# A change to a kernel

A Trainium2 kernel in Tile. Each change is traced through the code before it is run; then its result is given, and at the end why.

## The inputs

From the reference program:

~~~python
D_MODEL = 1024
BATCH = 1
SEQ = 512
DEPTH = 1
N_MEM = 256
GM_GROUPS = 4
GM_DIM = 128
GM_CHUNK = 128
GM_WIDTH = GM_GROUPS * GM_DIM
DN_HEADS = 4
DN_DK = 128
DN_DV = 128
DN_CHUNK = 64
CONV_W = 4
DN_QK = DN_HEADS * DN_DK
DN_V = DN_HEADS * DN_DV
MIX_WIDTH = GM_WIDTH + DN_V
D_FF = 4 * D_MODEL
XA_HEADS = 4
XA_DIM = D_MODEL // XA_HEADS
EPS = 1e-6
IN_SIZES = (GM_WIDTH, GM_WIDTH, DN_QK, DN_QK, DN_V, DN_V, DN_HEADS, DN_HEADS)
D_IN = 2 * GM_WIDTH + 2 * DN_QK + 2 * DN_V + 2 * DN_HEADS
PLE_DIM = 256
ML_HEADS = 4
ML_DQK = 128
ML_DV = 256
ML_CONV = 4
ML_CHUNK = 64
SW_Q_HEADS = 16
SW_KV_HEADS = 4
SW_HEAD_DIM = 64
SW_WINDOW = 128
D_FF_2 = 4 * D_MODEL
ML_QK_W = ML_HEADS * ML_DQK
ML_V_W = ML_HEADS * ML_DV
SW_Q_W = SW_Q_HEADS * SW_HEAD_DIM
SW_KV_W = SW_KV_HEADS * SW_HEAD_DIM
SPLIT_SIZES = (2 * ML_QK_W, ML_V_W, ML_V_W, 2 * ML_HEADS, SW_Q_W, SW_KV_W, SW_KV_W, D_MODEL, D_MODEL)
N_IN = sum(SPLIT_SIZES)
_drawn_inputs = setup_inputs
def setup_inputs(seed=0):
    out = dict(first_inputs(seed))
    for name, value in second_inputs(seed + 1).items():
        if name != "x":
            out[name + "_2"] = value
    return out
def setup_inputs(seed=0):
    import zlib
    import numpy as np
    out = dict(_drawn_inputs(seed))
    spreads = {}
    factors = {'norm_mix': 2.988,
     'gm_ln_g': 8.0,
     'gm_ln_b': 8.0,
     'gm_bs': 6.104,
     'dn_onorm': 6.638,
     'norm_xa': 8.0,
     'norm_mem': 8.0,
     'norm_ffn': 10.263,
     'mlstm_norm_g_2': 4.117,
     'sinks_2': 8.0,
     'norm_ple_g_2': 27.26}
    for name, (base, spread) in spreads.items():
        noise = np.random.default_rng([zlib.crc32(name.encode()), seed]).standard_normal(out[name].shape)
        drawn = base * np.exp(spread * noise) if base else spread * noise
        out[name] = __import__('jax').numpy.asarray(drawn.astype(out[name].dtype))
    for name, factor in factors.items():
        out[name] = (out[name] * factor).astype(out[name].dtype)
    return out
~~~

## The kernel

This version passes the check below. Parts that the changes do not touch are left out, as marked.

~~~python
import math
from contextlib import ExitStack
import numpy as np
import concourse.bass as bass
import concourse.tile as tile
from concourse import mybir
F32 = mybir.dt.float32
F32R = mybir.dt.float32r
I32 = mybir.dt.int32
AF = mybir.ActivationFunctionType
ALU = mybir.AluOpType
AX = mybir.AxisListType
PSUM = bass.MemoryType.PSUM
P = 128
KT = 8
T = 512
NB = 4
EPS = 1e-6
NEG = -1.0e30
GC = math.sqrt(2.0 / math.pi)
VEC8 = ["norm_mix", "norm_xa", "norm_mem", "norm_ffn", "norm_final", "norm_mix_g_2",
        "mlstm_norm_g_2", "norm_mlp_g_2", "norm_ple_g_2", "final_norm_g_2"]
VCOL = {n: 8 * i for i, n in enumerate(VEC8)}
C_CONV1 = 8 * len(VEC8)
C_CONV2 = C_CONV1 + 48
C_ONORM = C_CONV2 + 32
NVEC = C_ONORM + 1
ROWS = [("dn_a_log", 4), ("dn_dt_bias", 4), ("b_if_2", 8), ("sinks_2", 16)]
RCOL = {}
# ... lines 30 to 33 left out
NROW = _c
MASKS = ["ident", "upper", "slower", "bd16", "bd32", "m16", "m32", "prev", "cur"]
BMASKS = ["ident16", "half"]
# ... lines 37 to 50 left out
class Kern:
    def __init__(self, tc, ctx, D, out, dbg=None):
        self.tc, self.nc, self.ctx, self.D, self.out = tc, tc.nc, ctx, D, out
        self.dbg = dbg or {}
        self.const = ctx.enter_context(tc.tile_pool(name="const", bufs=1))
        self.wp = ctx.enter_context(tc.tile_pool(name="wp", bufs=3))
        self.sp = ctx.enter_context(tc.tile_pool(name="sp", bufs=1))
        self.tp = ctx.enter_context(tc.tile_pool(name="tp", bufs=2))
        self.pd = ctx.enter_context(tc.tile_pool(name="pd", bufs=3, space=PSUM))
        self.ps = ctx.enter_context(tc.tile_pool(name="ps", bufs=1, space=PSUM))
        self.n = 0
    def uid(self, s):
        self.n += 1
        return f"{s}_{self.n}"
    def dump(self, name, ap):
        if name in self.dbg:
            self.nc.sync.dma_start(self.dbg[name], ap)
    def slot(self, i, shape, dt=F32):
        return (self.sp if i < 9 else self.sp2).tile(shape, dt, tag=f"S{i}", name=self.uid(f"S{i}"))
    def t(self, pool, shape, tag, dt=F32, bufs=None):
        return pool.tile(shape, dt, tag=tag, name=self.uid(tag), bufs=bufs)
    def psd(self):
        return self.pd.tile([P, T], F32, tag="d", name=self.uid("psd"))
    def psc(self, tag, bufs=None):
        return self.pc.tile([P, T], F32, tag=tag, name=self.uid(tag), bufs=bufs)
    def psums(self):
        return self.tc.tile_pool(name=self.uid("pc"), bufs=2, space=PSUM)
    def pss(self):
        return self.ps.tile([P, T], F32, tag="s", name=self.uid("pss"))
    def pair(self, sl, dt=F32R):
        a, b = (self.slot(i, [P, 4, T], dt) for i in sl)
        return [a[:, k] for k in range(4)] + [b[:, k] for k in range(4)]
    def mask(self, n):
        return self.masks[:, MASKS.index(n), :]
    def maskb(self, n, b=4):
        i = MASKS.index(n)
        return self.masks[:, i:i + 1, :].broadcast_to([P, b, P])
    def bmask(self, n):
        i = BMASKS.index(n)
        return self.bmasks[:, i:i + 1, :]
    def vcol(self, name, k):
        c = VCOL[name] + k
        return self.vec[:, c:c + 1]
    def row(self, name, w):
        return self.rows[:, RCOL[name]:RCOL[name] + w]
    def setup(self):
        nc, D = self.nc, self.D
        self.x = self.const.tile([P, KT, T], F32, name="x_fm")
        self.vec = self.const.tile([P, NVEC], F32, name="vec")
        nc.scalar.dma_start(self.vec, D["vec"])
        self.w0 = self.wgran("w_in_u", 0)
        for k in range(KT):
            nc.scalar.dma_start(self.x[:, k], D["x"][:, k])
        self.rows = self.const.tile([P, NROW], F32, name="rows")
        nm = len(MASKS) * P
        mt = self.const.tile([P, nm + 32 * len(BMASKS)], F32, name="masks")
# ... lines 107 to 110 left out
        self.ones = self.const.tile([P, P], F32, name="ones")
        nc.vector.memset(self.ones, 1.0)
        for c in (VCOL["mlstm_norm_g_2"],):
            nc.vector.tensor_scalar(out=self.vec[:, c:c + 8], in0=self.vec[:, c:c + 8], scalar1=0.5, scalar2=None, op0=ALU.mult)
        c0, c1 = C_CONV1, C_CONV2 + 32
        nc.vector.tensor_scalar(out=self.vec[:, c0:c1], in0=self.vec[:, c0:c1], scalar1=0.5, scalar2=None, op0=ALU.mult)
    def rsqrt(self, pool, v, n, tag):
        nc = self.nc
        i = self.t(pool, [P, n], tag + "i", I32)
        y = self.t(pool, [P, n], tag + "y")
        t = self.t(pool, [P, n], tag + "t")
        nc.vector.tensor_scalar(out=i, in0=v.bitcast(I32), scalar1=1, scalar2=None, op0=ALU.logical_shift_right)
        nc.vector.tensor_scalar(out=y.bitcast(I32), in0=i, scalar1=-1, scalar2=0x5f3759df, op0=ALU.mult, op1=ALU.add)
        for _ in range(3):
            nc.vector.tensor_tensor(out=t, in0=y, in1=y, op=ALU.mult)
            nc.vector.scalar_tensor_tensor(out=t, in0=t, scalar=-0.5, in1=v, op0=ALU.mult, op1=ALU.mult)
            nc.vector.scalar_tensor_tensor(out=y, in0=t, scalar=1.5, in1=y, op0=ALU.add, op1=ALU.mult)
        return y
    def softplus(self, pool, z, n, tag):
        nc = self.nc
        m = lambda s: self.t(pool, [P, n], tag + s)
        e, s, w, a = m("e"), m("s"), m("w"), m("a")
        nc.vector.tensor_scalar(out=s, in0=z, scalar1=-1.0, scalar2=None, op0=ALU.mult)
# ... lines 134 to 146 left out
    def wload(self, src, kt, n):
        nc = self.nc
        raw = self.t(self.wp, [P, kt, n], "wr", bufs=2)
        nc.sync.dma_start(raw, src)
        hi = self.t(self.wp, [P, kt, n], "wh", F32R)
        lo = self.t(self.wp, [P, kt, n], "wl", F32R)
        nc.scalar.copy(hi, raw)
        nc.vector.tensor_tensor(out=lo, in0=raw, in1=hi.bitcast(F32), op=ALU.subtract)
        return hi, lo
    def wgran(self, name, g, n=256, nk=8):
        src = self.D[name]
        parts = [self.wload(src[g, h], 4, n) for h in range(nk // 4)]
        hi = [parts[k // 4][0][:, k % 4] for k in range(nk)]
        lo = [parts[k // 4][1][:, k % 4] for k in range(nk)]
        return hi, lo
    def mm3(self, ps, ah, al, bh, bl, first, last):
        mm = self.nc.tensor.matmul
        mm(ps, ah, bh, start=first, stop=False)
        mm(ps, ah, bl, start=False, stop=False)
        mm(ps, al, bh, start=False, stop=last)
    def proj_fm(self, w, xh, xl, tiles, evac, ncol=T, pool=None):
        wh, wl = w
        nk = len(xh)
        for j, o in enumerate(tiles):
            ps = self.psd()
            c = slice(j * P, (j + 1) * P)
            for k in range(nk):
                self.mm3(ps[:, :ncol], wh[k][:, c], wl[k][:, c], xh[k], xl[k], k == 0, k == nk - 1)
            evac(o, ps[:, :ncol])
    def proj_fm2(self, w, xh, xl, tiles, evac):
        wh, wl = w
        pss = [self.psd() for _ in tiles]
        nk = len(xh)
        for k in range(nk):
            for j, ps in enumerate(pss):
                c = slice(j * P, (j + 1) * P)
                self.mm3(ps, wh[k][:, c], wl[k][:, c], xh[k], xl[k], k == 0, k == nk - 1)
        for o, ps in zip(tiles, pss):
            evac(o, ps)
    def proj_tm(self, w, xh, xl, n, evac, ntt=NB):
        wh, wl = w
        nk = len(xh)
        for tt in range(ntt):
            ps = self.psd()
            c = slice(tt * P, (tt + 1) * P)
            for k in range(nk):
                self.mm3(ps[:, :n], xh[k][:, c], xl[k][:, c], wh[k][:, :n], wl[k][:, :n], k == 0, k == nk - 1)
            evac(tt, ps[:, :n])
    def split_sb(self, hi, lo, src, scale=None):
        nc = self.nc
        if scale is None:
            nc.scalar.copy(hi, src)
            nc.vector.tensor_tensor(out=lo, in0=src, in1=hi.bitcast(F32), op=ALU.subtract)
        else:
            nc.scalar.activation(hi, src, AF.Copy, scale=scale)
            nc.vector.scalar_tensor_tensor(out=lo, in0=src, scalar=scale, in1=hi.bitcast(F32), op0=ALU.mult, op1=ALU.subtract)
    def sq_acc(self, acc, src, k, scale=None, n=T):
        nc = self.nc
        kw = {} if scale is None else {"scale": scale}
        if k == 0:
            nc.scalar.activation(acc, src, AF.Square, **kw)
        else:
            sq = self.t(self.tp, [P, n], "sq")
            nc.scalar.activation(sq, src, AF.Square, **kw)
            nc.gpsimd.tensor_tensor(out=acc, in0=acc, in1=sq, op=ALU.add)
    def tok_rs(self, acc, tag, ntt=NB, eps=EPS, mul=None):
        nc = self.nc
        ps = self.pss()
        for b in range(ntt):
            nc.tensor.matmul(ps[:, b:b + 1], acc[:, b * P:(b + 1) * P], self.ones[:, 0:1], start=True, stop=True)
        v = self.t(self.tp, [P, ntt], tag + "v")
        nc.vector.tensor_scalar(out=v, in0=ps[:, :ntt], scalar1=1.0 / 1024, scalar2=eps, op0=ALU.mult, op1=ALU.add)
        return self.rsqrt(self.tp, v, ntt, tag)
    def tok_bc(self, rs, tag, ntt=NB, pool=None):
        nc = self.nc
        rb = self.t(self.tp, [P, ntt, P], "e1")
        nc.vector.tensor_copy(rb, rs.rearrange("p (b o) -> p b o", o=1).broadcast_to([P, ntt, P]))
        ps = self.pss()
        for b in range(ntt):
            nc.tensor.transpose(ps[:, b * P:(b + 1) * P], rb[:, b], self.mask("ident"))
        bc = self.t(self.tp, [P, ntt * P], "bc", bufs=1)
        nc.scalar.copy(bc, ps[:, :ntt * P])
        return bc
    def norm_tile(self, k, xh, xl, acc, gname):
        self.split_sb(xh[k], xl[k], self.x[:, k], self.vcol(gname, k))
        self.sq_acc(acc, self.x[:, k], k)
    def new_acc(self):
        return self.t(self.tp, [P, T], "acc", bufs=1)
    def conv_silu(self, ps, rs_bc, col, out):
        nc = self.nc
        xr = self.t(self.tp, [P, T], "e1")
        nc.vector.tensor_tensor(out=xr, in0=ps, in1=rs_bc, op=ALU.mult)
        c = self.t(self.tp, [P, T], "e2")
        w = lambda j: self.vec[:, col + j:col + j + 1]
        nc.scalar.activation(c, xr, AF.Copy, scale=w(3))
        for j in (2, 1, 0):
            s = 3 - j
            nc.vector.scalar_tensor_tensor(out=c[:, s:], in0=xr[:, :T - s], scalar=w(j), in1=c[:, s:], op0=ALU.mult, op1=ALU.add)
        th = self.t(self.tp, [P, T], "sq")
        nc.scalar.activation(th, c, AF.Tanh)
        nc.vector.scalar_tensor_tensor(out=out, in0=th, scalar=1.0, in1=c, op0=ALU.add, op1=ALU.mult)
    def gelu2(self, x, out, n):
        nc = self.nc
        a = self.t(self.tp, [P, n], "e2")
        nc.scalar.activation(a, x, AF.Square)
        nc.vector.tensor_scalar(out=a, in0=a, scalar1=0.044715, scalar2=1.0, op0=ALU.mult, op1=ALU.add)
        nc.vector.tensor_tensor(out=a, in0=a, in1=x, op=ALU.mult)
        nc.scalar.activation(a, a, AF.Tanh, scale=GC)
        nc.vector.scalar_tensor_tensor(out=out, in0=a, scalar=1.0, in1=x, op0=ALU.add, op1=ALU.mult)
    def mixer(self):
        nc, tc, D = self.nc, self.tc, self.D
        xh, xl = self.pair((0, 1)), self.pair((2, 3))
        acc = self.new_acc()
        for k in range(KT):
            self.norm_tile(k, xh, xl, acc, "norm_mix")
        rs = self.tok_rs(acc, "rs")
        bc = self.tok_bc(rs, "bc")
        with tc.tile_pool(name="mx", bufs=2) as mp, self.psums() as self.pc:
            self.mp = mp
            self.gm(xh, xl, rs, bc)
            self.deltanet(xh, xl, rs, bc)
    def gm(self, xh, xl, rs, bc):
        nc, mp = self.nc, self.mp
        gu = self.slot(4, [P, 4, T])
        gw = self.slot(8, [P, 4, T])
        wsT = gw[:, 3].rearrange("p (g t) -> p g t", g=4)
        nc.scalar.dma_start(wsT, self.D["gm_ws"])
        nc.gpsimd.tensor_tensor(out=wsT, in0=wsT, in1=self.maskb("upper"), op=ALU.mult)
        gr = gw[:, 0:3]
        nc.scalar.dma_start(gr, self.D["gm_rows"].broadcast_to([P, 3, T]))
        vs = self.slot(7, [P, NB, 4, P])
        vl = [vs[:, c] for c in range(NB)]
        def ev_u(o, ps):
            xr = self.t(self.tp, [P, T], "e1")
            nc.vector.tensor_tensor(out=xr, in0=ps, in1=bc, op=ALU.mult)
            self.gelu2(xr, gu[:, o], T)
        def ev_v(g2):
            def f(tt, ps):
                xr = self.t(self.tp, [P, 256], "e1")
                nc.scalar.activation(xr, ps, AF.Copy, scale=rs[:, tt:tt + 1])
                v = self.t(self.tp, [P, 2, P], "sq")
                self.gelu2(xr, v.rearrange("p a b -> p (a b)"), 256)
                st = self.t(mp, [P, 2, 6], "gs", bufs=1)
                ag = self.t(mp, [P, 2, 2], "gt")
                for i in range(2):
                    nc.vector.bn_stats(out=st[:, i], in_=v[:, i])
                    nc.vector.bn_aggr(out=ag[:, i], in_=st[:, i])
                ve = self.t(mp, [P, 2], "ge")
                nc.vector.tensor_scalar(out=ve, in0=ag[:, :, 1], scalar1=4.0 * EPS, scalar2=None, op0=ALU.add)
                r = self.rsqrt(mp, ve, 2, "gr")
                dst = vl[tt][:, 2 * g2:2 * g2 + 2]
                for i in range(2):
                    nc.vector.tensor_scalar(out=dst[:, i], in0=v[:, i], scalar1=ag[:, i, 0:1], scalar2=r[:, i:i + 1], op0=ALU.subtract, op1=ALU.mult)
                c = slice(g2 * 256, g2 * 256 + 256)
                d2 = vl[tt].rearrange("p a b -> p (a b)")[:, c]
                nc.gpsimd.tensor_tensor(out=d2, in0=d2, in1=gr[:, 0, c], op=ALU.mult)
                nc.gpsimd.tensor_tensor(out=d2, in0=d2, in1=gr[:, 1, c], op=ALU.add)
            return f
        self.proj_fm2(self.w0, xh, xl, (0, 1), ev_u)
        self.proj_fm(self.wgran("w_in_u", 1), xh, xl, (2, 3), ev_u)
        for g in range(2):
            self.proj_tm(self.wgran("w_in_gv", g), xh, xl, 256, ev_v(g))
        ya_h, ya_l = self.slot(5, [P, 4, T], F32R), self.slot(6, [P, 4, T], F32R)
        for c in range(NB):
            ps = self.pss()
            for g in range(4):
                nc.tensor.matmul(ps[:, g * P:(g + 1) * P], vl[c][:, g], wsT[:, g], start=True, stop=True)
            m = self.t(self.tp, [P, 4, P], "e1")
            cs = slice(c * P, (c + 1) * P)
            nc.vector.tensor_tensor(out=m, in0=ps.rearrange("p (g t) -> p g t", g=4), in1=gr[:, 2].rearrange("p (g t) -> p g t", g=4), op=ALU.add)
            nc.vector.scalar_tensor_tensor(out=m, in0=m, scalar=0.5, in1=gu[:, :, cs], op0=ALU.mult, op1=ALU.mult)
            self.split_sb(ya_h[:, :, cs], ya_l[:, :, cs], m)
        self.ya = ([ya_h[:, k] for k in range(4)], [ya_l[:, k] for k in range(4)])
    def add_res(self, o, ps):
        self.nc.vector.tensor_tensor(out=self.x[:, o], in0=ps, in1=self.x[:, o], op=ALU.add)
    def deltanet(self, xh, xl, rs, bc):
        nc, mp = self.nc, self.mp
        ba = self.t(mp, [P, NB, 8], "ba", bufs=1)
        def ev_gate(c0, n):
            def f(tt, ps):
                r = rs[:, tt:tt + 1]
                if c0 + n > T:
                    nc.vector.tensor_scalar(out=ba[:, tt], in0=ps[:, T - c0:n], scalar1=r, scalar2=None, op0=ALU.mult)
                m = min(n, T - c0)
                g = self.t(self.tp, [P, 260], "e1")[:, :m]
                th = self.t(self.tp, [P, 260], "sq")[:, :m]
                nc.vector.tensor_scalar(out=g, in0=ps[:, :m], scalar1=r, scalar2=0.5, op0=ALU.mult, op1=ALU.mult)
                nc.scalar.activation(th, g, AF.Tanh)
                nc.vector.scalar_tensor_tensor(out=gate[:, tt, c0:c0 + m], in0=th, scalar=1.0, in1=g, op0=ALU.add, op1=ALU.mult)
            return f
        for h in range(4):
            q, k = self.t(mp, [P, T], "dq"), self.t(mp, [P, T], "dk")
            def ev_qk(o, ps, h=h, q=q, k=k):
                self.conv_silu(ps, bc, C_CONV1 + 4 * (4 * o + h), (q, k)[o])
            self.proj_fm(self.wgran("w_in_qk", h), xh, xl, (0, 1), ev_qk)
            if h % 2 == 0:
                v2 = [self.t(mp, [P, T], "dv") for _ in range(2)]
                def ev_v(o, ps, h=h, v2=v2):
                    self.conv_silu(ps, bc, C_CONV1 + 4 * (8 + h + o), v2[o])
                self.proj_fm(self.wgran("w_in_v", h // 2), xh, xl, (0, 1), ev_v)
            if h == 0:
                gate = self.slot(7, [P, NB, T])
                self.proj_tm(self.wgran("w_in_gate", 1, 260), xh, xl, 260, ev_gate(260, 260))
                pr = self.dn_prep(ba)
                self.proj_tm(self.wgran("w_in_gate", 0, 260), xh, xl, 260, ev_gate(0, 260))
                yb_h, yb_l = self.slot(4, [P, 4, T], F32R), self.slot(8, [P, 4, T], F32R)
            self.dn_head(h, q, k, v2[h % 2], pr, gate, yb_h, yb_l)
        for g in range(4):
            self.proj_fm(self.wgran("w_out_a", g, nk=4), *self.ya, (2 * g, 2 * g + 1), self.add_res)
        self.yb = ([yb_h[:, k] for k in range(4)], [yb_l[:, k] for k in range(4)])
    def dn_prep(self, ba):
        nc, mp = self.nc, self.mp
        m = lambda tag: self.t(mp, [P, NB, 4], tag, bufs=1)
        beta, z = m("beta"), m("dz")
        nc.scalar.activation(beta, ba[:, :, 0:4], AF.Tanh, scale=0.5)
        nc.vector.tensor_scalar(out=beta, in0=beta, scalar1=1.0, scalar2=0.5, op0=ALU.add, op1=ALU.mult)
        bias = lambda n: self.row(n, 4).rearrange("p (o h) -> p o h", o=1).broadcast_to([P, NB, 4])
        nc.vector.tensor_tensor(out=z, in0=ba[:, :, 4:8], in1=bias("dn_dt_bias"), op=ALU.add)
        sp = self.softplus(mp, z.rearrange("p b h -> p (b h)"), 16, "sf")
        ea = self.t(mp, [P, 4], "ea", bufs=1)
        nc.scalar.activation(ea, self.row("dn_a_log", 4), AF.Exp)
        g = m("dg")
        nc.vector.scalar_tensor_tensor(out=g, in0=sp.rearrange("p (b h) -> p b h", h=4), scalar=-1.0,
                                       in1=ea.rearrange("p (o h) -> p o h", o=1).broadcast_to([P, NB, 4]), op0=ALU.mult, op1=ALU.mult)
        g2 = g.rearrange("p b h -> p (b h)")
        ps = self.psc("c0")
        nc.tensor.matmul(ps[:, 0:16], self.mask("upper"), g2, start=True, stop=True)
        nc.tensor.matmul(ps[:, 16:32], self.ones, g2, start=True, stop=True)
        dd = self.t(mp, [P, 2, 16], "dd", bufs=1)
        nc.vector.tensor_copy(dd, ps[:, 0:32])
        ee = self.t(mp, [P, 3, NB, 4], "ee", bufs=1)
        e3 = ee.rearrange("p a b h -> p a (b h)")
        nc.scalar.activation(e3[:, 0:2], dd, AF.Exp)
        nc.vector.tensor_tensor(out=dd[:, 0], in0=dd[:, 1], in1=dd[:, 0], op=ALU.subtract)
        nc.scalar.activation(e3[:, 2], dd[:, 0], AF.Exp)
        return dict(beta=beta, g=g, edec=ee[:, 0], edl=ee[:, 1], wl=ee[:, 2])
    def dn_head(self, h, q, k, v, pr, gate, yb_h, yb_l):
        nc, mp = self.nc, self.mp
        V, TT = nc.vector, nc.vector.tensor_tensor
        blk = lambda ap, b: ap[:, b * P:(b + 1) * P]
        col = lambda ap: ap.rearrange("p (b o) -> p b o", o=1).broadcast_to([P, NB, P])
        b4 = lambda tag, bufs=2: self.t(mp, [P, NB, P], tag, bufs=bufs)
        v4 = lambda ps: ps.rearrange("p (b t) -> p b t", b=NB)
        ident = self.mask("ident")
        e = str(h % 2)
        psc = lambda: self.psc("c" + e)
        def transp(src):
            ps = psc()
            for b in range(NB):
                nc.tensor.transpose(blk(ps, b), blk(src, b), ident)
            return ps
        def mm4(lhs, rhs):
            ps = psc()
            for b in range(NB):
                nc.tensor.matmul(blk(ps, b), lhs(b), rhs(b), start=True, stop=True)
            return ps
        ss = self.t(mp, [P, 2, NB], "dss")
        psq = transp(q)
        for b in range(NB):
            nc.scalar.activation(blk(psq, b), blk(psq, b), AF.Square, accum_out=ss[:, 0, b:b + 1])
        psk = transp(k)
        for b in range(NB):
            nc.scalar.activation(blk(psq, b), blk(psk, b), AF.Square, accum_out=ss[:, 1, b:b + 1])
        s2 = ss.rearrange("p a b -> p (a b)")
        V.tensor_scalar(out=s2, in0=s2, scalar1=EPS, scalar2=None, op0=ALU.add)
        r = self.rsqrt(mp, s2, 8, "dr")
        s1 = self.t(mp, [P, NB], "ds1", bufs=1)
        TT(out=s1, in0=r[:, 4:8], in1=r[:, 4:8], op=ALU.mult)
        TT(out=s1, in0=s1, in1=pr["beta"][:, :, h], op=ALU.mult)
        kd = self.t(mp, [P, NB], "dkd", bufs=1)
        TT(out=kd, in0=s1, in1=pr["wl"][:, :, h], op=ALU.mult)
        ri = self.t(mp, [P, NB], "dvi", bufs=1)
        TT(out=ri, in0=ss[:, 1], in1=r[:, 4:8], op=ALU.mult)
        ed = pr["edec"][:, :, h:h + 1]
        slg = b4("slg", 1)
        nc.gpsimd.tensor_tensor(out=slg, in0=self.maskb("slower"), in1=pr["g"][:, :, h:h + 1].broadcast_to([P, NB, P]), op=ALU.mult)
        psD = mm4(lambda b: slg[:, b], lambda b: self.mask("upper"))
        E = slg
        nc.scalar.activation(E, v4(psD), AF.Exp)
        nc.gpsimd.tensor_tensor(out=E, in0=E, in1=self.maskb("upper"), op=ALU.mult)
        TT(out=E, in0=E, in1=col(s1), op=ALU.mult)
        kdec, ked, vt = b4("kdec"), b4("ked"), b4("vt")
        TT(out=ked, in0=v4(psk), in1=ed.broadcast_to([P, NB, P]), op=ALU.mult)
        TT(out=kdec, in0=v4(psk), in1=col(kd), op=ALU.mult)
        psG = mm4(lambda b: blk(k, b), lambda b: blk(k, b))
        M = b4("dM")
        TT(out=M, in0=v4(psG), in1=E, op=ALU.mult)
        psQ = mm4(lambda b: blk(k, b), lambda b: blk(q, b))
        QKT = b4("QKT")
        TT(out=QKT, in0=v4(psQ), in1=E, op=ALU.mult)
        psv = transp(v)
        TT(out=vt, in0=v4(psv), in1=col(ri), op=ALU.mult)
        b32 = lambda tag: self.t(mp, [P, NB, 32], tag + e, bufs=1)
        vn_ = lambda ps, n: ps[:, :NB * n].rearrange("p (b c) -> p b c", b=NB)
        flat = lambda ap: ap.rearrange("p b c -> p (b c)")
        split = lambda ap, c: ap.rearrange("p b (o c) -> p b o c", c=c)
        def mmp(lhs, rhs, n):
            ps = psc()
            for b in range(NB):
                nc.tensor.matmul(ps[:, b * n:(b + 1) * n], lhs[:, b], rhs(b), start=True, stop=True)
            return vn_(ps, n)
        def masked(out, n):
            nc.gpsimd.tensor_tensor(out=out, in0=M, in1=self.maskb(n), op=ALU.mult)
            return out
        Md = masked(b4("dT"), "bd16")
        psL = mmp(Md, lambda b: self.bmask("ident16")[:, 0, :16], 16)
        Lp, Rp = b32("dVb")[:, :, :16], b32("dY")[:, :, :16]
        nc.scalar.copy(Lp, psL)
        Vt, Mo = b4("dV"), b4("dA" + e, 1)
        bl = lambda t, o: t[0:32].rearrange("p b c -> p (b c)")[:, o:o + 256].rearrange("p (r c) -> p r c", r=16)
        Lb, Tb, Ob = bl(Vt, 0), bl(Vt, 256), bl(Mo, 0)
        nc.gpsimd.memset(Tb, 0.0)
        nc.gpsimd.memset(flat(Tb)[:, 0::17], 1.0)
        for b in range(NB):
            nc.sync.dma_start(Lb[8 * b:8 * b + 8], Lp[:, b])
        for j in range(15):
            n, m = 15 - j, j + 1
            nc.vector.tensor_tensor(out=Ob[:, :n, :m], in0=Lb[:, m:, j:m].broadcast_to([32, n, m]),
               in1=Tb[:, j:m, :m].broadcast_to([32, n, m]), op=ALU.mult)
            nc.vector.tensor_tensor(out=Tb[:, m:, :m], in0=Tb[:, m:, :m], in1=Ob[:, :n, :m], op=ALU.subtract)
        for b in range(NB):
            nc.sync.dma_start(Rp[:, b], Tb[8 * b:8 * b + 8])
        T_ = b32("dTb")
        TT(out=split(T_, 16), in0=split(Rp, 16).broadcast_to([P, NB, 2, 16]),
           in1=split(self.bmask("half"), 16).broadcast_to([P, NB, 2, 16]), op=ALU.mult)
        Md = masked(Md, "m16")
        masked(Mo, "m32")
        for lv, Mx in ((16, Md), (32, Mo)):
            psY = mmp(Mx, lambda b: T_[:, b], 32)
            Vb = b32("dVb")
            V.transpose(flat(Vb), flat(T_))
            nc.vector.tensor_tensor(out=split(Vt, 32), in0=split(Vb, 32).broadcast_to([P, NB, 4, 32]),
               in1=split(self.maskb("bd32"), 32), op=ALU.mult)
            Y = b32("dY")
            nc.scalar.copy(Y, psY)
            Z = mmp(Vt, lambda b: Y[:, b], 32)
            if lv == 16:
                TT(out=T_, in0=T_, in1=Z, op=ALU.subtract)
        Zs, Zt = b32("dY"), b32("dVb")
        nc.scalar.activation(Zs, Z, AF.Copy, scale=-1.0)
        V.transpose(flat(Zt), flat(Zs))
        for i in (0, 64):
            nc.scalar.copy(Vt[i:i + 32, :, i + 32:i + 64], Zt[i + 32:i + 64])
        Tt = Md
        ps = psc()
# ... lines 492 to 497 left out
        A = b4("dA" + e, 1)
# ... lines 499 to 502 left out
        TT(out=Vt[0:64, :, 64:128], in0=Vt[0:64, :, 64:128], in1=v4(psV)[0:64, :, 0:64], op=ALU.subtract)
        psu = mm4(lambda b: Vt[:, b], lambda b: vt[:, b])
        up, wT = b4("up"), b4("wT")
        nc.scalar.copy(up, v4(psu))
        psw = mm4(lambda b: ked[:, b], lambda b: Vt[:, b])
        nc.scalar.copy(wT, v4(psw))
        o = b4("do", 1)
        S = None
        for b in range(NB):
# ... lines 512 to 519 left out
            if b < NB - 1:
                ps2 = psc()
                nc.tensor.matmul(ps2[:, :P], kdec[:, b], vn, start=True, stop=True)
                S = self.t(mp, [P, P], "dS" + e)
                if b == 0:
                    V.tensor_copy(S, ps2[:, :P])
                else:
                    V.scalar_tensor_tensor(out=S, in0=S0, scalar=pr["edl"][:, b, h:h + 1], in1=ps2[:, :P], op0=ALU.mult, op1=ALU.add)
            ps3 = psc()
            nc.tensor.matmul(ps3[:, :P], QKT[:, b], vn, start=True, stop=True)
# ... lines 530 to 545 left out
        TT(out=sc, in0=sc, in1=f, op=ALU.mult)
        nc.gpsimd.tensor_tensor(out=o, in0=o, in1=gate[:, :, h * P:(h + 1) * P], op=ALU.mult)
        TT(out=o, in0=o, in1=col(sc), op=ALU.mult)
        psy = psc()
        for b in range(NB):
            nc.tensor.transpose(blk(psy, b), o[:, b], ident)
        self.split_sb(yb_h[:, h], yb_l[:, h], psy, self.vec[:, C_ONORM:C_ONORM + 1])
    def w_out1(self):
        xh, xl = self.pair((9, 10)), self.pair((11, 12))
        acc = self.new_acc()
        def ev(o, ps):
            self.add_res(o, ps)
            self.norm_tile(o, xh, xl, acc, "norm_xa")
        for g in range(4):
            self.proj_fm(self.wgran("w_out_b", g, nk=4), *self.yb, (2 * g, 2 * g + 1), ev)
        self.dump("x1", self.x)
        return xh, xl, acc
    def memory(self):
        nc = self.nc
        M = 256
        mh, ml = self.slot(0, [P, KT, M], F32R), self.slot(1, [P, KT, M], F32R)
        acc = self.t(self.tp, [P, M], "acc", bufs=1)
        for k in range(KT):
# ... lines 569 to 572 left out
        rs = self.tok_rs(acc, "rsm", 2)
        bc = self.tok_bc(rs, "bcm", 2)
        ah, al = [mh[:, k] for k in range(KT)], [ml[:, k] for k in range(KT)]
        kh, kl = self.slot(2, [P, KT, M], F32R), self.slot(3, [P, KT, M], F32R)
        def ev_k(o, ps):
            t = self.t(self.tp, [P, M], "e1")
            nc.vector.tensor_tensor(out=t, in0=ps, in1=bc, op=ALU.mult)
            self.split_sb(kh[:, o], kl[:, o], t)
        for g in range(4):
            self.proj_fm(self.wgran("xa_wk", g), ah, al, (2 * g, 2 * g + 1), ev_k, ncol=M)
        vh, vl = self.slot(5, [P, 2, 1024], F32R), self.slot(6, [P, 2, 1024], F32R)
        def ev_v(g):
            def f(tt, ps):
                c = slice(256 * g, 256 * g + 256)
                self.split_sb(vh[:, tt, c], vl[:, tt, c], ps, rs[:, tt:tt + 1])
            return f
        for g in range(4):
            self.proj_tm(self.wgran("xa_wv", g), ah, al, 256, ev_v(g), ntt=2)
        return kh, kl, vh, vl
    def xattn(self, xh, xl, acc, mem):
# ... lines 593 to 597 left out
        with self.tc.tile_pool(name="xa", bufs=2) as xp, self.psums() as self.pc:
# ... lines 599 to 602 left out
            for h in range(4):
                q = self.slot((0, 1, 7, 4)[h], [P, 4, T], F32R)
                def ev_q(o, ps, q=q):
                    self.split_sb(q[:, o], q[:, 2 + o], ps)
                self.proj_fm(self.wgran("xa_wq", h), xh, xl, (0, 1), ev_q)
                qs.append(q)
                pT = self.t(xp, [P, 4, T], "pT", F32R)
# ... lines 610 to 632 left out
                for o in range(2):
# ... lines 634 to 637 left out
                    if o == 0:
                        O = self.slot((0, 1, 7, 4)[h], [P, 4, T], F32R)
# ... lines 640 to 642 left out
        xh, xl = self.pair((9, 10)), self.pair((11, 12))
        acc = self.new_acc()
        def ev(o, ps):
            self.add_res(o, ps)
            self.norm_tile(o, xh, xl, acc, "norm_ffn")
        for g in range(4):
            self.proj_fm(self.wgran("xa_wo", g), oh, ol, (2 * g, 2 * g + 1), ev)
        self.dump("x2", self.x)
        return xh, xl, acc
    def ffn(self, w1, w2, xh, xl, acc, evac):
        nc = self.nc
        rs = self.tok_rs(acc, "rs")
        bc = self.tok_bc(rs, "bc")
        H = {}
        def up(q):
            s = (0, 1, 2, 3) if q % 2 == 0 else (4, 5, 6, 7)
            hh, hl = self.pair(s[:2]), self.pair(s[2:])
            def ev(o, ps):
                t = self.t(self.tp, [P, T], "e1")
                nc.vector.scalar_tensor_tensor(out=t, in0=ps, scalar=0.0, in1=bc, op0=ALU.max, op1=ALU.mult)
                nc.scalar.activation(t, t, AF.Square)
                self.split_sb(hh[o], hl[o], t)
            for g in range(4):
                self.proj_fm(self.wgran(w1, 4 * q + g), xh, xl, (2 * g, 2 * g + 1), ev)
            H[q] = hh, hl
        def down(q, ev):
            for g in range(4):
                self.proj_fm(self.wgran2(w2, 4 * q + g), *H[q], (2 * g, 2 * g + 1), ev)
        up(0)
        up(1)
# ... lines 673 to 678 left out
    def wgran2(self, name, g):
        return self.wgran(name, g)
    def between(self):
        nc = self.nc
# ... lines 683 to 685 left out
        xh, xl = self.pair((0, 1)), self.pair((2, 3))
        acc, acc2 = self.new_acc(), None
        def ev(o, ps):
            nonlocal acc2
            if o == 0:
                acc2 = self.slot(9, [P, T])
            self.add_res(o, ps)
            self.split_sb(xh[o], xl[o], self.x[:, o], g12[:, o:o + 1])
            self.sq_acc(acc, self.x[:, o], o)
            self.sq_acc(acc2, self.x[:, o], o, scale=self.vcol("norm_final", o))
        def fin():
# ... lines 697 to 706 left out
            nc.vector.tensor_tensor(out=r2, in0=r2, in1=r1, op=ALU.mult)
            b1 = self.tok_bc(r1, "bc")
            for k in range(KT):
                nc.vector.scalar_tensor_tensor(out=self.x[:, k], in0=self.x[:, k], scalar=self.vcol("norm_final", k), in1=b1, op0=ALU.mult, op1=ALU.mult)
            bc = self.tok_bc(r2, "bc")
            self.dump("x4", self.x)
            return xh, xl, r2, bc
        return ev, fin
    def mixer2(self, xh, xl, rs, bc):
        nc, tc = self.nc, self.tc
        with tc.tile_pool(name="sw0", bufs=1) as s0:
            yaf = [self.slot(i, [P, 4, T]) for i in (4, 5)]
            ksw = self.t(s0, [P, 2, T], "ksw")
            ga = [self.t(s0, [P, 4, T], f"G{i}") for i in range(2)]
            with tc.tile_pool(name="ml", bufs=2) as mp, self.psums() as self.pc:
                self.mp = mp
                self.mlstm(xh, xl, rs, bc, yaf)
            vhl = self.slot(8, [P, NB, 4, P], F32R)
            def ev_k(o, ps):
                nc.vector.tensor_tensor(out=ksw[:, o], in0=ps, in1=bc, op=ALU.mult)
            def ev_v(tt, ps):
                p4 = ps.rearrange("p (j d) -> p j d", j=4)
                self.split_sb(vhl[:, tt, :, 0:64], vhl[:, tt, :, 64:128], p4, rs[:, tt:tt + 1])
            self.proj_fm(self.wgran("w_in_ks", 0), xh, xl, (0, 1), ev_k)
            self.proj_tm(self.wgran("w_in_vs", 0), xh, xl, 256, ev_v)
            ybf = [self.slot(i, [P, 4, T]) for i in (6, 7)]
            with tc.tile_pool(name="sw", bufs=2) as mp, self.psums() as self.pc:
                self.mp = mp
                self.swa(xh, xl, rs, ksw, vhl, ybf)
            def ev_g(dst):
                def f(o, ps):
                    t = self.t(self.tp, [P, T], "e1")
                    nc.vector.tensor_tensor(out=t, in0=ps, in1=bc, op=ALU.mult)
                    nc.scalar.activation(dst[o // 4][:, o % 4], t, AF.Tanh, scale=0.5)
                return f
            for g in range(4):
                self.proj_fm(self.wgran("w_in_ga", g), xh, xl, (2 * g, 2 * g + 1), ev_g(ga))
            with tc.tile_pool(name="sgb", bufs=1) as sgb:
                gb = [self.t(sgb, [P, 4, T], f"H{i}") for i in range(2)]
                for g in range(4):
                    self.proj_fm(self.wgran("w_in_gb", g), xh, xl, (2 * g, 2 * g + 1), ev_g(gb))
                ah, al = self.pair((0, 1)), self.pair((2, 3))
                for k in range(KT):
                    self.split_sb(ah[k], al[k], yaf[k // 4][:, k % 4])
                def ev_a(o, ps):
                    g = ga[o // 4][:, o % 4]
                    nc.vector.scalar_tensor_tensor(out=g, in0=g, scalar=1.0, in1=ps, op0=ALU.add, op1=ALU.mult)
                for g in range(4):
                    self.proj_fm(self.wgran("w_br_a", g), ah, al, (2 * g, 2 * g + 1), ev_a)
                bh = self.pair((4, 5))
                t0, t1 = (self.t(sgb, [P, 4, T], f"L{i}", F32R) for i in range(2))
# ... lines 758 to 761 left out
                def ev_b(o, ps):
                    t = self.t(self.tp, [P, T], "e1")
                    nc.vector.scalar_tensor_tensor(out=t, in0=gb[o // 4][:, o % 4], scalar=1.0, in1=ps, op0=ALU.add, op1=ALU.mult)
                    nc.gpsimd.tensor_tensor(out=t, in0=t, in1=ga[o // 4][:, o % 4], op=ALU.add)
                    self.split_sb(mh[o], ml[o], t)
                for g in range(4):
                    self.proj_fm(self.wgran("w_br_b", g), bh, bl, (2 * g, 2 * g + 1), ev_b)
        return mh, ml
    def mlstm(self, xh, xl, rs, bc, yaf):
        nc, mp = self.nc, self.mp
        gt = self.t(mp, [P, NB, 8], "gt", bufs=1)
        pr = None
        W = 258
        for h in range(4):
            ov = self.slot(6 + h % 2, [P, NB, 514])
            tho, va = ov[:, :, 0:256], ov[:, :, 256:514]
            def ev_o(tt, ps, tho=tho):
                r = rs[:, tt:tt + 1]
                n = ps.shape[-1]
                if n > 256:
                    nc.vector.scalar_tensor_tensor(out=gt[:, tt], in0=ps[:, 256:264], scalar=r, in1=self.row("b_if_2", 8), op0=ALU.mult, op1=ALU.add)
                nc.scalar.activation(tho[:, tt], ps[:, 0:256], AF.Tanh, scale=rsh[:, tt:tt + 1])
            if h == 0:
                rsh = self.t(mp, [P, NB], "rsh", bufs=1)
                nc.vector.tensor_scalar(out=rsh, in0=rs, scalar1=0.5, scalar2=None, op0=ALU.mult)
                self.proj_tm(self.wgran("w_in_o0", 0, 264), xh, xl, 264, ev_o)
                pr = self.ml_prep(gt)
            else:
                self.proj_tm(self.wgran("w_in_o", h - 1), xh, xl, 256, ev_o)
            q, k = self.t(mp, [P, T], "mq"), self.t(mp, [P, T], "mk")
            def ev_qk(o, ps, h=h, q=q, k=k):
                self.conv_silu(ps, bc, C_CONV2 + 4 * (4 * o + h), (q, k)[o])
            self.proj_fm(self.wgran("w_in_qk2", h), xh, xl, (0, 1), ev_qk)
            nc.gpsimd.memset(va[:, :, 256:W], 1.0)
            def ev_v(tt, ps, va=va):
                nc.scalar.activation(va[:, tt, 0:256], ps, AF.Copy, scale=rs[:, tt:tt + 1])
            self.proj_tm(self.wgran("w_in_v2", h), xh, xl, 256, ev_v)
            self.ml_head(h, q, k, va, tho, pr, yaf)
    def ml_prep(self, gt):
        nc, mp = self.nc, self.mp
        TT, TS = nc.vector.tensor_tensor, nc.vector.tensor_scalar
        m = lambda tag: self.t(mp, [P, NB, 4], tag, bufs=1)
        z = m("z")
        TS(out=z, in0=gt[:, :, 4:8], scalar1=-1.0, scalar2=None, op0=ALU.mult)
        sp = self.softplus(mp, z.rearrange("p b h -> p (b h)"), 16, "sf")
        nc.vector.tensor_scalar(out=sp, in0=sp, scalar1=-1.0, scalar2=None, op0=ALU.mult)
        ps = self.psc("m0")
# ... lines 809 to 845 left out
    def ml_head(self, h, q, k, va, tho, pr, yaf):
        nc, mp = self.nc, self.mp
        TT, TS, STT = nc.vector.tensor_tensor, nc.vector.tensor_scalar, nc.vector.scalar_tensor_tensor
        W = 258
        ident = self.mask("ident")
        ev = str(h % 2)
        psc = lambda: self.psc("m" + ev)
        blk = lambda ap, b: ap[:, b * P:(b + 1) * P]
        v4 = lambda ps: ps.rearrange("p (b t) -> p b t", b=NB)
        hc = lambda n: pr[n][:, :, h:h + 1]
        rb = self.t(mp, [P, NB, P], "E" + ev)
        nc.vector.tensor_copy(rb, hc("rm").broadcast_to([P, NB, P]))
# ... lines 858 to 860 left out
        E = self.t(mp, [P, NB, P], "E" + ev)
        for tt in range(NB):
            TS(out=E[:, tt], in0=pR[:, tt], scalar1=pr["c"][:, tt, h:h + 1], scalar2=0.0, op0=ALU.subtract, op1=ALU.max)
        nc.scalar.activation(E, E, AF.Exp, scale=-1.0)
        nc.gpsimd.tensor_tensor(out=E, in0=E, in1=self.maskb("upper"), op=ALU.mult)
# ... lines 866 to 868 left out
        PT = self.t(mp, [P, NB, P], "PT", bufs=1)
# ... lines 870 to 877 left out
        C = None
        for tt in range(NB):
            be, al = pr["be"][:, tt, h:h + 1], pr["al"][:, tt, h:h + 1]
            pX = psc()
            nc.tensor.matmul(pX[:, :W], PT[:, tt], va[:, tt], start=True, stop=True)
# ... lines 883 to 887 left out
            if tt < NB - 1:
                pK = psc()
                nc.tensor.matmul(pK[:, :W], kw[:, tt], va[:, tt], start=True, stop=True)
                Cn = self.t(mp, [P, W], "C" + ev)
                nc.scalar.activation(Cn, pK[:, :W], AF.Copy, scale=pr["dB"][:, tt, h:h + 1])
                if tt > 0:
                    STT(out=Cn, in0=C, scalar=pr["dA"][:, tt, h:h + 1], in1=Cn, op0=ALU.mult, op1=ALU.add)
                C = Cn
            junk = self.t(mp, [P, 256], "junk" + ev, bufs=1)
            nc.scalar.activation(junk, hh[:, tt, 0:256], AF.Square, accum_out=ss[:, tt:tt + 1])
        den, rd = self.t(mp, [P, NB], "den"), self.t(mp, [P, NB], "rd")
        STT(out=rd, in0=hh[:, :, 256], scalar=-1.0, in1=hh[:, :, 256], op0=ALU.mult, op1=ALU.max)
        TT(out=rd, in0=rd, in1=pr["em"][:, :, h], op=ALU.max)
        nc.vector.reciprocal(rd, rd)
        TT(out=ss, in0=ss, in1=rd, op=ALU.mult)
# ... lines 903 to 915 left out
    def swa(self, xh, xl, rs, ksw, vhl, ybf):
        nc, mp = self.nc, self.mp
        TT, TS, STT = nc.vector.tensor_tensor, nc.vector.tensor_scalar, nc.vector.scalar_tensor_tensor
# ... lines 919 to 924 left out
        for j in range(4):
            qs = self.t(mp, [P, 4, T], "qs", F32R)
            def ev_q(o, ps, qs=qs):
                for a in range(2):
                    n, f = half[a], half[1 - a]
                    e = 2 * o + a
                    nc.scalar.copy(qs[n, e], ps[n])
                    TT(out=qs[f, e], in0=ps[n], in1=qs[n, e].bitcast(F32), op=ALU.subtract)
            self.proj_fm(self.wgran("w_in_qs", j), xh, xl, (0, 1), ev_q)
            kd = self.t(mp, [P, 2, T], "kd", F32R, bufs=1)
            n, f = half[j % 2], half[1 - j % 2]
# ... lines 936 to 941 left out
            for nb in range(NB):
# ... lines 943 to 945 left out
                L = [self.t(mp, [P, 2, 256], "lg", bufs=4) for _ in range(2)]
# ... lines 947 to 985 left out
    def tail(self):
        nc = self.nc
        xh, xl = self.pair((0, 1)), self.pair((2, 3))
        acc = self.new_acc()
        def ev(o, ps):
            self.add_res(o, ps)
            self.norm_tile(o, xh, xl, acc, "norm_ple_g_2")
        def ple():
            self.dump("x6", self.x)
            raw = self.slot(9, [P, 2, T])
            nc.sync.dma_start(raw, self.D["p"])
            ph = self.slot(10, [P, 4, T], F32R)
            for i in range(2):
                self.split_sb(ph[:, i], ph[:, 2 + i], raw[:, i])
            pp = [self.slot(i, [P, 4, T]) for i in (11, 12)]
            def ev_p(o, ps):
                nc.scalar.copy(pp[o // 4][:, o % 4], ps)
            for g in range(4):
                w = self.wload(self.D["w_ple_proj"][g], 2, 256)
                self.proj_fm(([w[0][:, i] for i in range(2)], [w[1][:, i] for i in range(2)]),
                             [ph[:, i] for i in range(2)], [ph[:, 2 + i] for i in range(2)], (2 * g, 2 * g + 1), ev_p)
            rs = self.tok_rs(acc, "rs")
            bc = self.tok_bc(rs, "bc")
            acc3 = self.new_acc()
            def ev_g(o, ps, c=slice(0, T)):
                x = self.x[:, o, c]
                n = x.shape[-1]
                t = self.t(self.tp, [P, n], "e1")
                nc.vector.tensor_tensor(out=t, in0=ps, in1=bc[:, c], op=ALU.mult)
                nc.scalar.activation(t, t, AF.Tanh, scale=0.5)
                nc.vector.scalar_tensor_tensor(out=t, in0=t, scalar=1.0, in1=pp[o // 4][:, o % 4, c], op0=ALU.add, op1=ALU.mult)
                nc.vector.scalar_tensor_tensor(out=x, in0=t, scalar=0.5, in1=x, op0=ALU.mult, op1=ALU.add)
                self.sq_acc(acc3[:, c], x, o, n=n)
                nc.scalar.activation(x, x, AF.Copy, scale=self.vcol("final_norm_g_2", o))
            for g in range(3):
                self.proj_fm(self.wgran("w_ple_gate", g), xh, xl, (2 * g, 2 * g + 1), ev_g)
            wh, wl = self.wgran("w_ple_gate", 3)
            for h in range(2):
                c = slice(256 * h, 256 * h + 256)
                xs = [[a[:, c] for a in y] for y in (xh, xl)]
                self.proj_fm((wh, wl), *xs, (6, 7), lambda o, ps: ev_g(o, ps, c), ncol=256)
                ps = self.pss()
                for b in range(2):
# ... lines 1029 to 1042 left out
def body(tc, D, out, dbg=None):
    with ExitStack() as ctx:
        K = Kern(tc, ctx, D, out, dbg)
# ... lines 1046 to 1048 left out
        with tc.tile_pool(name="sp2", bufs=1) as K.sp2:
# ... lines 1050 to 1055 left out
        with tc.tile_pool(name="sp3", bufs=1) as K.sp2:
            xh, xl = K.pair((9, 10)), K.pair((11, 12))
            acc = K.new_acc()
            def ev(o, ps):
                K.nc.vector.scalar_tensor_tensor(out=K.x[:, o], in0=ps, scalar=0.5, in1=K.x[:, o], op0=ALU.mult, op1=ALU.add)
                K.norm_tile(o, xh, xl, acc, "norm_mlp_g_2")
            for g in range(4):
                K.proj_fm(K.wgran("w_out_2", g), mh, ml, (2 * g, 2 * g + 1), ev)
            K.dump("x5", K.x)
            ev, ple = K.tail()
            K.ffn("w_up_2", "w_down_2", xh, xl, acc, ev)
            ple()
def gran(w, n=256):
    kk, nn = w.shape
    return np.ascontiguousarray(w.reshape(kk // 512, 4, P, nn // n, n).transpose(3, 0, 2, 1, 4))
def fm(a):
    return np.ascontiguousarray(a.T.reshape(-1, P, a.shape[0]).transpose(1, 0, 2))
def colpack(v):
    return v.reshape(-1, P).T
def layout(i):
    a = {n: np.asarray(v) for n, v in i.items()}
    sq = lambda n: a[n][0]
    o = {}
    o["x"], o["mem"], o["p"] = fm(a["x"][0]), fm(a["mem"][0]), fm(a["p_2"][0, 0])
# ... lines 1080 to 1087 left out
    o["w_in_u"], o["w_in_gv"] = gran(w[:, 0:512]), gran(w[:, 512:1024])
    perm = lambda q, k: np.concatenate([b[:, h * P:(h + 1) * P] for h in range(4) for b in (q, k)], axis=1)
    o["w_in_qk"] = gran(perm(w[:, 1024:1536], w[:, 1536:2048]))
    o["w_in_v"] = gran(w[:, 2048:2560])
    o["w_in_gate"] = gran(w[:, 2560:3080], 260)
    o["gm_ws"] = np.ascontiguousarray(sq("gm_ws").transpose(2, 0, 1))
    o["gm_rows"] = np.concatenate([a[n].reshape(1, 1, -1) for n in ("gm_ln_g", "gm_ln_b", "gm_bs")], axis=1)
# ... lines 1095 to 1110 left out
def kernel(**inputs):
# ... lines 1112 to 1116 left out
    for n, v in lay.items():
        arrays[f"in_{n}_dram"] = v
        D[n] = nc.dram_tensor(f"in_{n}_dram", v.shape, mybir.dt.from_np(v.dtype), kind="ExternalInput").ap()
    out = nc.dram_tensor("out_0_dram", (P, KT, T), F32, kind="ExternalOutput").ap()
# ... lines 1121 to 1126 left out
~~~

## The check

Each version is built for the chip and then run in the instruction-level simulator with its race detector on. The run must end, and the outputs must be finite and agree with the reference within bounds. A version can fail by a data race, a semaphore race, a deadlock, NaN or inf, wrong values, a read of memory that it has not written, or a refusal by the build. The simulator fills memory that was never written with NaN and refuses most reads of bytes that still belong to an earlier tile. Tile gives a tile its slot at its first write; tiles of one tag take their slots in the order in which the code first writes them, while other ready work may be reordered; a deadlock over slots is found when the kernel is built.

## Change 1, to the kernel above

~~~diff
--- before.py
+++ after.py
@@ -334,25 +334,41 @@
                 nc.scalar.activation(th, g, AF.Tanh)
                 nc.vector.scalar_tensor_tensor(out=gate[:, tt, c0:c0 + m], in0=th, scalar=1.0, in1=g, op0=ALU.add, op1=ALU.mult)
             return f
-        for h in range(4):
-            q, k = self.t(mp, [P, T], "dq"), self.t(mp, [P, T], "dk")
-            def ev_qk(o, ps, h=h, q=q, k=k):
-                self.conv_silu(ps, bc, C_CONV1 + 4 * (4 * o + h), (q, k)[o])
-            self.proj_fm(self.wgran("w_in_qk", h), xh, xl, (0, 1), ev_qk)
-            if h % 2 == 0:
-                v2 = [self.t(mp, [P, T], "dv") for _ in range(2)]
-                def ev_v(o, ps, h=h, v2=v2):
-                    self.conv_silu(ps, bc, C_CONV1 + 4 * (8 + h + o), v2[o])
-                self.proj_fm(self.wgran("w_in_v", h // 2), xh, xl, (0, 1), ev_v)
-            if h == 0:
-                gate = self.slot(7, [P, NB, T])
-                self.proj_tm(self.wgran("w_in_gate", 1, 260), xh, xl, 260, ev_gate(260, 260))
-                pr = self.dn_prep(ba)
-                self.proj_tm(self.wgran("w_in_gate", 0, 260), xh, xl, 260, ev_gate(0, 260))
-                yb_h, yb_l = self.slot(4, [P, 4, T], F32R), self.slot(8, [P, 4, T], F32R)
-            self.dn_head(h, q, k, v2[h % 2], pr, gate, yb_h, yb_l)
-        for g in range(4):
+        qk, v = {}, {}
+        def do_qk(h):
+            qk[h] = self.t(mp, [P, T], "dq"), self.t(mp, [P, T], "dk")
+            self.proj_fm(self.wgran("w_in_qk", h), xh, xl, (0, 1),
+                         lambda o, ps: self.conv_silu(ps, bc, C_CONV1 + 4 * (4 * o + h), qk[h][o]))
+        def do_v(h):
+            for o in range(2):
+                v[h + o] = self.t(mp, [P, T], "dv")
+            self.proj_fm(self.wgran("w_in_v", h // 2), xh, xl, (0, 1),
+                         lambda o, ps: self.conv_silu(ps, bc, C_CONV1 + 4 * (8 + h + o), v[h + o]))
+        def do_gate(g):
+            self.proj_tm(self.wgran("w_in_gate", g, 260), xh, xl, 260, ev_gate(260 * g, 260))
+        def do_wa(g):
             self.proj_fm(self.wgran("w_out_a", g, nk=4), *self.ya, (2 * g, 2 * g + 1), self.add_res)
+        def do_head(h):
+            self.dn_head(h, *qk[h], v[h], pr, gate, yb_h, yb_l)
+        do_qk(0)
+        do_v(0)
+        gate = self.slot(7, [P, NB, T])
+        do_gate(1)
+        pr = self.dn_prep(ba)
+        yb_h, yb_l = self.slot(4, [P, 4, T], F32R), self.slot(8, [P, 4, T], F32R)
+        do_gate(0)
+        do_head(0)
+        do_qk(1)
+        do_head(1)
+        do_wa(0)
+        do_wa(1)
+        do_qk(2)
+        do_v(2)
+        do_head(2)
+        do_wa(2)
+        do_qk(3)
+        do_head(3)
+        do_wa(3)
         self.yb = ([yb_h[:, k] for k in range(4)], [yb_l[:, k] for k in range(4)])
     def dn_prep(self, ba):
         nc, mp = self.nc, self.mp
~~~

### Trace

1. Hunk inventory. There is one hunk, inside `deltanet`, after `ev_gate`.
   - The `for h in range(4)` loop and the trailing `for g in range(4)` loop over `w_out_a` are removed.
   - `qk, v = {}, {}` and the helpers `do_qk`, `do_v`, `do_gate`, `do_wa` and `do_head` are added. They touch tags "dq", "dk" and "dv" (pool `mp`, two slots each), the weight tags "wr", "wh" and "wl", and PSUM tag "d".
   - The straight-line calls run qk0, v0, gate tile, gate 1, prep, yb tiles, gate 0, head 0, qk1, head 1, wa0, wa1, qk2, v2, head 2, wa2, qk3, head 3, wa3.
   - `yb_h, yb_l` (S4, S8) are now requested before `do_gate(0)` instead of after it.
   - The four `w_out_a` granules move from after head 3 to between the heads. They write `self.x`.

2. Closures. Could a lambda see a later `h`? In `do_qk(h)` the lambda uses `h` of that call's frame, and `proj_fm` calls `evac(o, ps[:, :ncol])` before `do_qk` returns.
   For h=0, o=0 the column is C_CONV1+0 and the output is `qk[0][0]`. For o=1 it is C_CONV1+16 and `qk[0][1]`. The old code had `4 * (4 * o + h)` and `(q, k)[o]`. At h=3, o=1 both give C_CONV1+28.
   The indices are equal on every trip.

3. Values of v. The old code used `v2[o]` at column `C_CONV1 + 4 * (8 + h + o)` and then passed `v2[h % 2]`.
   New: `do_v(0)` fills `v[0]`, `v[1]` at columns 32 and 36, with granule 0 // 2 = 0. `do_v(2)` fills `v[2]`, `v[3]` at columns 40 and 44, with granule 1. Head 1 takes `v[1]` and head 3 takes `v[3]`, which matches `v2[1]` in both cases.
   Is the key present when the lambda looks it up? `v[h + o] = self.t(...)` runs for both o before `proj_fm`. The lambda only indexes the dictionary.

4. Free names in the helpers. `do_head` reads `pr`, `gate`, `yb_h` and `yb_l`; `ev_gate` reads `gate`. All are locals of `deltanet`, bound later than the defs but needed only at call time.
   `gate = self.slot(7, ...)` precedes `do_gate(1)`. `pr` is bound before `do_head(0)`, and so are the yb tiles. `ba` is allocated at the top, as before.
   `self.dn_head(h, *qk[h], v[h], pr, gate, yb_h, yb_l)` expands to h, q, k, v, pr, gate, yb_h, yb_l: eight arguments against `def dn_head(self, h, q, k, v, pr, gate, yb_h, yb_l)`. The count agrees.

5. Gate offsets. `ev_gate(260 * g, 260)` gives (260, 260) for g=1 and (0, 260) for g=0.
   For g=1, `c0 + n = 520 > 512`, so `ba[:, tt]` takes `ps[:, 252:260]`, eight columns, and m = 252 columns go to gate 260..511. For g=0, 260 is not above 512, so m = 260 and gate 0..259 is written. Together they cover 512 columns.
   `dn_prep(ba)` comes after gate 1 in the code, so `ba` is written before it is read. Head 0, which reads gate columns 0..127, follows gate 0. Head 2 reads 256..383, spanning both halves, also written by then.

6. The earlier yb request. S4 last held `gu` and S8 held `gw`. Does asking sooner take the slot sooner? A tile gets its slot at its first write, which is `self.split_sb(yb_h[:, h], yb_l[:, h], psy, ...)` at the end of head 0.
   Between the old and new request places stands only `do_gate(0)`, which touches S7, "e1", "sq", weights and PSUM "d". Neither S4 nor S8 is requested by anything there.
   `gu` and `gw` are last read in `gm`, whose reads are all emitted earlier; the first yb write therefore has only finished readers to follow.

7. Slots of "dq", "dk", "dv". Trip by trip: qk0 takes slot one, qk1 slot two. qk2 needs the release of `qk[0]`, whose last reader is in head 0, before qk2 in the code. qk3 needs head 1 finished, also earlier.
   "dv": v[0] and v[1] take both slots. v[2] needs head 0 and v[3] needs head 1, and `do_v(2)` is after `do_head(1)`.
   Does holding old tiles in a Python dictionary keep them alive? A release follows a tile's accessors; no later access of `qk[0]` or `v[0]` is traced. No slot cycle arises here.

8. Weight slots. `wgran(..., nk=4)` runs one `wload`: one "wr", one "wh", one "wl". A full `wgran` uses two of each against two "wr" and three "wh"/"wl".
   `do_wa(0)` has released nothing early and keeps nothing after its `proj_fm`: the operands are two local lists, consumed in that call. At the middle, wa1 takes one granule, then qk2 takes two; the third "wh" in rotation waits on matmuls of wa0 or wa1, which themselves wait only on `ya`, their own weights and PSUM "d".
   None of those depends on qk2, so the waiting runs in one direction. The widths of 256 and 260 are unchanged.

9. Input `self.ya` of the moved granules. It sits in S5 and S6, fully written in `gm` for c = 0..3 before `deltanet`. Does a head overwrite S5 or S6? `dn_head`'s printed lines allocate only from `mp` by tag, and yb is in S4 and S8. xh/xl are S0..S3, gate S7.
   The `memory` function takes S5 and S6 again, but it is a separate method, and `self.ya` has its last reader inside `do_wa(3)`. `nk = len(xh)` is 4, matching the four-k weights.

10. Output `self.x`. `add_res` reads and writes `self.x[:, o]`, o = 0..7, two per granule. Does anything between the heads read x? The normed input was already split into xh/xl in `mixer`, and `sq_acc` read x there. `conv_silu` and the gates read `ps`, `bc` and `rs`.
   The next user in the printed lines is `w_out1`'s `add_res`, after all four granules. Each o gets one addition here as before, so even the float order per element stays the same.

11. PSUM. The granules use `psd`, tag "d", three banks; the heads use `psc` "c0"/"c1", two banks each; `pss` has one: 3 + 4 + 1 = 8 banks, no new tag. Interleaved wa matmuls go to tag "d" banks, not to banks the heads accumulate in, so a `start=True` there clears no head group.
   The Trainium skill's PSUM page states that the clear covers the whole bank holding the output and only that bank; the two groups are in distinct banks. Reuse of a "d" bank waits for the `add_res` read by Tile's tracked dependencies.

12. New operands. None: `add_res` is a VectorE add of one PSUM input and one SBUF input, which satisfies the one-PSUM-input rule. No GpSimd access to PSUM is introduced.
   Semaphores are Tile's; no explicit wait was in the removed block. Lines 492 to 545 of `dn_head` are partly left out, but their call arguments are the same objects in content.

13. Forecast. The riskiest new access is the early `self.x` update by `do_wa(0)` and the S4/S8 request before `do_gate(0)`. The first is closed by `mixer`, where `norm_tile` has already produced xh/xl; the second by first-write placement at `split_sb(yb_h[:, h], ...)`. The change is a reordering of independent work with identical arithmetic, and a pass is expected.

Verdict before the run: it passes the check (chance of passing: 95 in 100).

### Result

The version passed the check.

## Why change 1 passed

A near version read memory that it had not written, or went out of bounds:

~~~text
RuntimeError: Attempt to read data for sbuf tensor S7_184_1048 (id: 171) accessed memory that's potentially conflicting with
  - S7_30_188 (line 69, 
~~~

From that version to this one:

~~~diff
--- before.py
+++ after.py
@@ -357,8 +357,8 @@
         pr = self.dn_prep(ba)
         yb_h, yb_l = self.slot(4, [P, 4, T], F32R), self.slot(8, [P, 4, T], F32R)
+        do_gate(0)
         do_head(0)
         do_qk(1)
         do_head(1)
-        do_gate(0)
         do_wa(0)
         do_wa(1)
~~~

The place most easily broken is `gate`, one S7 tile written in two parts. `do_gate(1)` writes columns 260..511 (m = 512 − 260 = 252), and `do_gate(0)` writes 0..259. The first write gives the tile its slot, so the slot is held while 260 columns of each `tt` still carry the bytes of the earlier S7 tile.

`dn_head` reads `gate[:, :, h * P:(h + 1) * P]`: head 0 takes 0..127, head 1 takes 128..255, and head 2 takes 256..383, across both parts. In the passing version `do_gate(0)` stands directly before `do_head(0)`, so every column is written before its first read.

The near version differs only in placing `do_gate(0)` after `do_head(1)`. Heads 0 and 1 there read only columns that `do_gate(1)` never wrote. The message reports a read of `S7_184_1048` conflicting with `S7_30_188`; likely these are `gate` and `vs` of `gm`, which also used slot 7, but the printed part does not name the reading instruction.

The deciding rule comes from the check's statement and the message: most reads of bytes still belonging to an earlier tile are refused. The code's call order satisfies it. The moved `w_out_a` granules are safe because, apart from their own `add_res`, the printed `deltanet` path reads `xh`/`xl`, not `self.x`.

On a chip. No chip run of this version is shown, and a pass in the simulator leaves that open.

The trace in hindsight. Step 5 decided it: it recounted both gate parts and placed head 0 and head 2 after gate 0. Step 13 named `self.x` and S4/S8 as riskiest, though the near run failed on S7.

Step 1, "The four `w_out_a` granules move from after head 3 to between the heads", is false: `do_wa(3)` still stands after `do_head(3)`, so only three granules move. Step 9, "allocate only from `mp` by tag", is false: `psc` takes PSUM tiles from `self.pc`. Neither changes the conclusion.

Steps 9, 11 and 12 rested partly on left-out lines of `dn_head`. The pass settles the slot order and the moved `x` updates for the simulator.

To carry over. When calls that fill parts of one tile are reordered, list the columns each call writes and each reader takes. The slot is granted at the first partial write, so holding the tile does not show that the columns read have been written.
